# A change to a kernel

A Trainium2 kernel in raw Bass. Each change is traced through the code before it is run; then its result is given, and at the end why.

## The inputs

From the reference program:

~~~python
D_MODEL = 1024
BATCH = 1
SEQ = 512
DEPTH = 2
DEC_BATCH = 8
DEC_SEQ = 16
PAST_LEN = 512
CHUNK = 64
N_AB = (DEPTH + 1) // 2
N_ATT = DEPTH // 2
D_A = D_MODEL // 2
HEAD_A = 64
H_A = D_A // HEAD_A
DECAY_LORA = 64
AAA_LORA = 64
GATE_LORA = 128
A_COLS = 3 * D_A + DECAY_LORA + AAA_LORA + GATE_LORA
LNX_EPS = 64e-5
D_B = D_MODEL - D_A
GROUP_CH = 16
N_GROUPS = D_B // GROUP_CH
P_STATE = 64
AB_COLS = A_COLS + D_B
HEAD_DIM = 64
N_HEADS = D_MODEL // HEAD_DIM
N_KV = 4
GQ = N_HEADS // N_KV
WINDOW = 128
WIN_CHUNKS = WINDOW // CHUNK
WIN_BUF = min(WINDOW, PAST_LEN)
QKV_COLS = (N_HEADS + 2 * N_KV) * HEAD_DIM
SCALE = HEAD_DIM ** -0.5
D_FF = 4 * D_MODEL
RMS_EPS = 1e-6
kernel_name = 'hybrid_rwkv7_s5_swa_stream_step'
~~~

The reference program's inputs, by name, type and shape:

~~~text
x_prompt: float32 [1, 512, 1024]
x_sample: float32 [8, 16, 1024]
state_rwkv: float32 [1, 8, 8, 64, 64]
state_shift: float32 [1, 8, 1792]
state_ssm_re: float32 [1, 8, 32, 64]
state_ssm_im: float32 [1, 8, 32, 64]
cache_k: float32 [1, 8, 128, 4, 64]
cache_v: float32 [1, 8, 128, 4, 64]
norm_mix: float32 [2, 1024]
norm_ffn: float32 [2, 1024]
ab_w_in: float32 [1, 1024, 2304]
ab_mu: float32 [1, 1792]
rwkv_w0: float32 [1, 512]
rwkv_w2: float32 [1, 64, 512]
rwkv_a0: float32 [1, 512]
rwkv_a2: float32 [1, 64, 512]
rwkv_g2: float32 [1, 128, 512]
rwkv_k_k: float32 [1, 512]
rwkv_k_a: float32 [1, 512]
rwkv_r_k: float32 [1, 8, 64]
rwkv_lnx_w: float32 [1, 512]
rwkv_lnx_b: float32 [1, 512]
s5_lam_re: float32 [1, 32, 64]
s5_lam_im: float32 [1, 32, 64]
s5_log_dt: float32 [1, 32]
s5_b_re: float32 [1, 32, 64, 16]
s5_b_im: float32 [1, 32, 64, 16]
s5_c_re: float32 [1, 32, 16, 64]
s5_c_im: float32 [1, 32, 16, 64]
s5_d: float32 [1, 512]
s5_w_glu: float32 [1, 512, 512]
ab_w_out: float32 [1, 1024, 1024]
att_w_qkv: float32 [1, 1024, 1536]
att_q_norm: float32 [1, 64]
att_k_norm: float32 [1, 64]
att_sinks: float32 [1, 16]
att_w_out: float32 [1, 1024, 1024]
ffn_w1: float32 [2, 1024, 4096]
ffn_w2: float32 [2, 4096, 1024]
~~~

## The kernel

This version passes the check below. Parts that the changes do not touch are left out, as marked.

~~~python
from contextlib import ExitStack
import concourse.bass as bass
from concourse import mybir
F32 = mybir.dt.float32
F32R = mybir.dt.float32r
ALU = mybir.AluOpType
ACT = mybir.ActivationFunctionType
AX = mybir.AxisListType
P = 128
D = 1024
KT = D // P
NP_TOK, NB, ST = 512, 8, 16
T = NP_TOK + NB * ST
HALF = T // 2
NPAIR = 4
A_TILES = 14
ZW = 1 + NP_TOK + NB * (1 + ST)
CH = 64
NCH = NP_TOK // CH
L5 = 8
NC5 = T // L5
NCP = NP_TOK // L5
NPR5 = 16
SLOT = 2048
FF_TILES = 16
# ... lines 26 to 31 stand in the diff
N_IN, N_OUT, N_FF, N_QKV = 9, 4, 8, 6
SLOTS = N_IN + N_OUT + 4 * N_FF + N_QKV + N_OUT + 4 * N_FF
# ... lines 34 to 38 left out
IN_TILES = [12, 13, 14, 15, 16, 17, 0, 1, 4, 5, 8, 9, 2, 3, 6, 7, 10, 11]
# ... lines 40 to 52 left out
C_RST = C_M16 + 16
CST_COLS = C_RST + T
def hybrid_step(nc, xT, w, prm, cst, shift, w2a2, g2, wglu, bc5, h05, s0, ckT, cv, cko, cvo,
                y, o_shift, o_srw, o_prw, o_s5p, o_s5s, o_kv, o_ck, o_cv):
    with ExitStack() as ctx:
        def sb(name, shape, dt=F32, c=ctx):
            return c.enter_context(nc.sbuf_tensor(name, shape, dt))
        PS = ctx.enter_context(nc.psum_tensor("PS", [P, 8, 512], F32))
        X = sb("X", [P, KT, T])
        WR = sb("WR", [P, 2, SLOT])
        PR = sb("PR", [P, PRM_COLS])
        CS = sb("CS", [P, CST_COLS])
        SC = sb("SC", [P, 4, T])
        ZL = sb("ZL", [P, A_TILES, 1 + NB])
        HP = sb("HP", [P, 8])
        SK = sb("SK", [P, 24])
        KN = sb("KN", [P, 20])
# ... lines 70 to 76 stand in the diff
        with ExitStack() as c1:
            HH = sb("HH", [P, FF_TILES, T], F32R, c1)
# ... lines 79 to 81 left out
        XHB, XLB = HH[:, 0:KT], HH[:, KT:2 * KT]
        with ExitStack() as c3:
# ... lines 84 to 95 left out
            Z = sb("Z", [P, A_TILES, ZW], F32, c3)
            UF = sb("UF", [P, 4, L5, NC5], F32, c3)
            with ExitStack() as c4:
# ... lines 99 to 106 left out
                RHO = sb("RHO", [P, 4, NCP], F32, c4)
                HE = sb("HE", [P, 2, NPR5], F32, c4)
                HB = sb("HB", [P, 2, 3, NPR5, NB], F32, c4)
            XS, HS, GQ, GT = [UF[:, a].rearrange("p (i j) c -> p i j c", i=2) for a in range(4)]
            ET = SC[:, :, :].rearrange("p a c -> p (a c)")[:, 0:2 * NPR5 * NCP].rearrange("p (a b c) -> p a b c", a=2, b=NPR5)
            HS4 = TM[:, 0:2, 4 * NCP:8 * NCP].rearrange("p a (j c) -> p a j c", j=4)
# ... lines 113 to 119 stand in the diff
            TL, BO, O0 = SC[:, 0:2], [SC[:, 2], Z[:, 12, 0:T]], SC[:, 3]
            WG = WR[:, 0].rearrange("p (k c) -> p k c", k=4)
            GO = [Z[:, n, 0:T] for n in (13, 4, 8, 5)]
            GO5 = [g.rearrange("p (t c) -> p t c", t=L5) for g in GO]
            def RT(p):
                return Z[:, 4 + p, 0:T]
            def KAPPA(p):
                return Z[:, 8 + p, 0:T]
# ... lines 128 to 139 left out
        XF = X[:, :, :].rearrange("p k t -> p (k t)")
        UC = XF[:, 0:2560].rearrange("p (a g c) -> p a g c", a=4, g=8)
        CLA = XF[:, 2560:3712].rearrange("p (i j t c) -> p i j t c", i=2, j=4, t=L5 + 1)
        TOE = XF[:, 3712:4736].rearrange("p (g c) -> p g c", g=8)
        GS5 = XF[:, 4736:4864]
        BBP = XF[:, 4864:5120].rearrange("p (i j c) -> p i j c", i=2, j=4)
# ... lines 146 to 166 left out
        def LO(p):
            return Z[:, 4 + p, 0:T]
        def LC(p):
            return Z[:, 8 + p, 0:T]
# ... lines 171 to 174 left out
            return PR[:, PRM[name][0]:PRM[name][0] + PRM[name][1]]
        def cstt(i):
# ... lines 177 to 183 stand in the diff
        def half_mask(at):
            return CS[:, at:at + 64]
        def prompt_cols(ap2d):
            return ap2d[:, 0:NP_TOK].rearrange("p (c t) -> p t c", t=L5)
        def sample_cols(ap2d, h):
            return ap2d[:, NP_TOK:T].rearrange("p (b h t) -> p h t b", h=2, t=L5)[:, h]
        def sem(name):
            return ctx.enter_context(nc.semaphore(name))
        params_in, cst_in, rst_in = sem("params_in"), sem("cst_in"), sem("rst_in")
        x_in = [sem(f"x_in{k}") for k in range(KT)]
# ... lines 194 to 196 left out
        unit_done = sem("unit_done")
        unit_evac = sem("unit_evac")
        sq_added = sem("sq_added")
        sq_ready, norm_sum, rms_ready = sem("sq_ready"), sem("norm_sum"), sem("rms_ready")
        xn_hi, xn_lo = sem("xn_hi"), sem("xn_lo")
# ... lines 202 to 204 left out
        ud_out = [sem(f"ud_out{a}") for a in range(4)]
# ... lines 206 to 210 left out
        g5_done, gs5_evac, gd_out, toe_in = sem("g5_done"), sem("gs5_evac"), sem("gd_out"), sem("toe_in")
        xs_done, xs_evac, hs_ready = sem("xs_done"), sem("xs_evac"), sem("hs_ready")
        y5_done, g_sq, g_arg, g_tanh, g_out = sem("y5_done"), sem("g_sq"), sem("g_arg"), sem("g_tanh"), sem("g_out")
        glu_done, glu_tanh, glu_out = sem("glu_done"), sem("glu_tanh"), sem("glu_out")
        z_edge, zl_ready, lora_w_in, s0_in = sem("z_edge"), sem("zl_ready"), sem("lora_w_in"), sem("s0_in")
        srw_stored, prw_stored = sem("srw_stored"), sem("prw_stored")
        ln_inv, ln_spread, ln_scaled = sem("ln_inv"), sem("ln_spread"), sem("ln_scaled")
        rwkv_zeros, bonus_in = sem("rwkv_zeros"), sem("bonus_in")
# ... lines 219 to 224 stand in the diff
        tr_done, tok_ready, gram_done, gm_ready = sem("tr_done"), sem("tok_ready"), sem("gram_done"), sem("gm_ready")
        lv_done, u0_done, u0_ready = sem("lv_done"), sem("u0_done"), sem("u0_ready")
# ... lines 227 to 244 left out
        stored = sem("stored")
# ... lines 246 to 249 left out
            def o(ins):
                n[0] += 1
                ins.then_inc(s, 1)
                eng.wait_ge(s, n[0])
            return o
        stages, at = {}, 0
# ... lines 256 to 286 left out
            return ap2d[:, t0 * P:(t0 + n) * P].rearrange("p (i c k) -> p i c k", c=2, k=64)
        def group_banks(g, at):
# ... lines 289 to 299 stand in the diff
            return 4 if p == NPAIR - 1 else 6
        def active(l):
# ... lines 302 to 305 left out
        def _(sp):
            for k in range(KT):
                if k == 1:
                    sp.dma_start(PR[:, :], prm).then_inc(params_in, 16)
                    sp.dma_start(WR[:, 0], w[0]).then_inc(w_in[0], 16)
                sp.dma_start(X[:, k], xT[:, k]).then_inc(x_in[k], 16)
            sp.dma_start(CS[:, 0:C_RST], cst[:, 0:C_RST]).then_inc(cst_in, 16)
            sp.dma_start(WR[:, 1], w[1]).then_inc(w_in[1], 16)
            def load(i):
                for r in range(2):
                    sp.wait_ge(w_split, 4 * i + (2 * r - 2))
                    sp.dma_start(WR[:, r], w[bass.ds(2 * i + r, 1)].rearrange("a p c -> p (a c)")).then_inc(w_in[r], 16)
            def load_in(n):
                sp.wait_ge(w_split, 2 * n - 2)
                sp.dma_start(WR[:, n % 2], w[n]).then_inc(w_in[n % 2], 16)
            def toeplitz(j5):
                sp.wait_ge(gs5_evac, j5 + 1)
                sp.dma_start(GD[j5], GS5).then_inc(gd_out, 16)
                sp.wait_ge(gd_out, 16 * (j5 + 1))
                if j5 > 0:
                    sp.wait_ge(y5_done, j5)
                rows = GD[j5].rearrange("(g c) x -> c g x", c=16)
                for n in range(L5):
                    sp.dma_start(TOE[16 * (7 - n):16 * (8 - n), :, 16 * n:P], rows[:, :, 0:P - 16 * n]).then_inc(toe_in, 16)
# ... lines 330 to 341 left out
            sp.wait_ge(w_split, 2 * N_IN)
            sp.dma_start(WG, wglu).then_inc(glu_w_in, 16)
            for a in range(4):
                sp.wait_ge(g_out, a + 1)
                sp.dma_start(YD[a], UC[:, a].rearrange("p g c -> p (g c)")).then_inc(yd_out, 16)
                sp.wait_ge(yd_out, 16 * (a + 1))
            for a in range(4):
                rows = YD[a].rearrange("(t c) (g n) -> g c t n", c=16, g=8)
# ... lines 350 to 357 stand in the diff
            with sp.Fori((N_IN + 3) // 2, SLOTS // 2) as i:
                load(i)
            if SLOTS % 2:
                sp.wait_ge(w_split, 2 * (SLOTS - 2))
                sp.dma_start(WR[:, 0], w[SLOTS - 1]).then_inc(w_in[0], 16)
        @block.gpsimd
        def _(pool):
            def wslot(i):
                return w[i] if isinstance(i, int) else w[bass.ds(i, 1)].rearrange("a p c -> p (a c)")
            def split(r, k, reused):
                if reused:
                    pool.wait_ge(unit_done, 4 * k + (2 * r - 2))
# ... lines 370 to 375 left out
            def mix(tile, dst):
                zp = Z[:, tile, 1 + NP_TOK:ZW].rearrange("p (b t) -> p b t", b=NB)
                ds_ = dst[:, NP_TOK:T].rearrange("p (b t) -> p b t", b=NB)
                gt(dst[:, 0:NP_TOK], Z[:, tile, 0:NP_TOK], Z[:, tile, 1:1 + NP_TOK], S_)
                o(gt(ds_, zp[:, :, 0:ST], zp[:, :, 1:1 + ST], S_))
                o(gt(dst, dst, prm_col("mu", tile).broadcast_to((P, T)), M))
                gt(dst[:, 0:NP_TOK], dst[:, 0:NP_TOK], Z[:, tile, 1:1 + NP_TOK], A)
                return gt(ds_, ds_, zp[:, :, 1:1 + ST], A)
            def beta_kappa(p):
# ... lines 385 to 387 left out
                gt(KAPPA(p), RKV[:, 1], TP[:, 1], M).then_inc(bk_ready, 1)
            def masked(a, src):
                four = (P, 4, 2, 64)
# ... lines 391 to 402 stand in the diff
                    pool.wait_ge(tr_done, 5 * p + 5)
                    if p + 1 < NPAIR:
                        pool.wait_ge(bonus_ready, p + 1)
                        mix(4 + p + 1, RKV[:, 1]).then_inc(mixed, 1)
                        mix(p + 1, RKV[:, 0])
                        mix(8 + p + 1, RKV[:, 2]).then_inc(mixed, 1)
# ... lines 409 to 413 left out
                    if p + 1 < NPAIR:
# ... lines 415 to 423 left out
            pool.wait_ge(gh_done, 2 * NPAIR)
            pool.wait_ge(ro_done, NPAIR)
# ... lines 426 to 432 left out
        def _(pe):
# ... lines 434 to 441 left out
            def xn_wait(n):
                def wait(k):
                    pe.wait_ge(xn_hi, n * KT + k + 1)
                    pe.wait_ge(xn_lo, n * KT + k + 1)
# ... lines 446 to 467 left out
            def slot(name, i, u, xh, xl, kt, first=None, between=None):
# ... lines 469 to 473 left out
                for j in range(2):
# ... lines 475 to 493 left out
                    if not between:
                        last.then_inc(unit_done, 1)
# ... lines 496 to 502 left out
            def s5_transposes(j5):
                pe.wait_ge(m1t_ready, j5 + 1)
                if j5 > 0:
                    pe.wait_ge(gs5_evac, j5)
                    pe.wait_ge(xs_evac, 2 * j5)
# ... lines 508 to 511 left out
            def s5_ends(j5):
                pe.wait_ge(u_relayout[j5], 16 * L5)
                pe.wait_ge(m1_ready, 2 * j5 + 2)
                for ri in range(2):
# ... lines 516 to 520 left out
                    last.then_inc(xs_done, 1)
            def s5_kernel(j5):
                pe.wait_ge(cl_ready, j5 + 1)
                pe.wait_ge(bbp_ready, j5 + 1)
                pe.wait_ge(xs_evac, 2 * j5 + 1)
                for j in range(4):
                    for ri in range(2):
                        last = mm(PS[32 * j:32 * j + 32, 4, 0:P], BBP[:, ri, j],
                                  CL(j5)[:, ri, j, 0:L5].rearrange("p t c -> p (t c)"), start=(ri == 0), stop=(ri == 1))
                last.then_inc(g5_done, 1)
            def s5_y(j5, j):
# ... lines 532 to 536 left out
                for g in range(2):
                    q, out = slice(64 * g, 64 * g + 64), PS[:, 6 + g, j * NC5:(j + 1) * NC5]
                    mm(out, TOE[:, 2 * j + g], UC[:, j5, 4 * g + j], start=True, stop=False)
                    for ri in range(2):
                        last = mm(out, CL(j5)[q, ri, j, 1:1 + L5].rearrange("p t c -> p (t c)"), HS[q, ri, j],
# ... lines 542 to 560 stand in the diff
                pe.wait_ge(*((bonus_ready, j + 2) if j + 1 < NPAIR else (ab_out, j)))
                for k in range(4):
# ... lines 563 to 572 left out
                return last
            def wa(p, low):
# ... lines 575 to 580 stand in the diff
                    pe.wait_ge(wa_act, 2 * p + 1)
                if p > 1 and low == 1:
# ... lines 583 to 588 stand in the diff
                for t in range(5):
                    last = mm(PS[:, kk_bank(p), 2 * t:2 * t + 2], TP[:, 4, t * P:(t + 1) * P], BD[:, 0:P:64],
# ... lines 591 to 600 left out
            def ln_mean(p):
                if p + 2 < NPAIR:
                    pe.wait_ge(wa_act, 2 * (p + 2) + 1)
# ... lines 604 to 621 left out
            def gate(p):
                pe.wait_ge(ln_scaled, p + 1)
                if p + 2 < NPAIR:
                    pe.wait_ge(b_ready, p + 3)
                pe.wait_ge(g2_in, 16)
                halves(ln_bank(p), G2[:, p * P:(p + 1) * P], TL[:, 1]).then_inc(ln_sum, 1)
            def bonus(p):
# ... lines 629 to 634 stand in the diff
            QUADS = [(c, hh) for c in range(2) for hh in range(2)]
            def half(x):
                return slice(64 * x, 64 * x + 64)
# ... lines 638 to 666 left out
            def gram(p, g):
                n = len(GROUPS[g])
                for i, t in enumerate(GROUPS[g]):
                    for a, x in enumerate((BETA, KAPPA(p))):
                        for c, hh in QUADS:
                            at, tok = 256 * i + P * a, slice(t * P + 64 * c, t * P + 64 * c + 64)
# ... lines 673 to 683 left out
            def values_in(p):
# ... lines 685 to 689 left out
                for t in range(5):
                    for hh in range(2):
                        at, gm = P * (t % 4) + 64 * hh, gm_at(t, hh, 2)
# ... lines 693 to 696 left out
            def level_x(p, l):
                for g in active(l):
                    pe.wait_ge(*((tt_first, 3 * p + g + 1) if l == 0 else (tt_ready, lvn(p, l - 1, g) + 1)))
                    for i, t in enumerate(GROUPS[g]):
                        for hh in range(2):
                            at, gm, t0 = P * i + 64 * hh, gm_at(t, hh, 0), tt_at(t, 0, hh)
# ... lines 703 to 706 left out
            def level_t(p, l):
                for g in active(l):
                    pe.wait_ge(xm_ready, lvn(p, l, g) + 1)
                    for i, t in enumerate(GROUPS[g]):
                        for hh in range(2):
                            xm, t1 = xm_at(t, hh), tt_at(t, 1, hh)
                            if l + 1 < LEVELS[g]:
                                at = 256 * i + 64 * hh
# ... lines 715 to 717 left out
                            at = 256 * i + P + 64 * hh
# ... lines 719 to 722 left out
            def tile_au(p, g):
                pe.wait_ge(tt_ready, lvn(p, LEVELS[g] - 1, g) + 1)
                pe.wait_ge(u0_ready, p + 1)
                for i, t in enumerate(GROUPS[g]):
                    for hh in range(2):
                        at, t1 = 256 * i + P * hh, tt_at(t, 1, hh)
# ... lines 729 to 738 left out
            def tile_gh(p, g):
                pe.wait_ge(au_ready, 3 * p + g + 2)
                reads(p, g)
                for i, t in enumerate(GROUPS[g]):
                    at, ah = 256 + 64 * i, 384 + 64 * i
# ... lines 744 to 790 left out
            def front(p):
                pe.wait_ge(bk_ready, 2 * (p + 1))
                pe.wait_ge(feat_ready, p + 1)
                if p > 0:
# ... lines 795 to 811 stand in the diff
                    by_token(p, i)
                    step(3 + i)
# ... lines 814 to 821 left out
            def middle(p):
                nxt, prev = p + 1 < NPAIR, p > 0
# ... lines 824 to 850 left out
                if nxt:
                    bonus(p + 1)
                level_t(p, 4)
            def end(p):
# ... lines 855 to 859 left out
                sample_h(p)
# ... lines 861 to 868 stand in the diff
                for p in range(NPAIR):
# ... lines 870 to 872 left out
                for c in range(1, NCH):
                    chain(NPAIR - 1, c)
                outputs(NPAIR - 1)
                ln_mean(NPAIR - 1)
# ... lines 877 to 880 left out
            def value_rows(lo, hi):
                pe.wait_ge(unit_evac, unit0("qkv") + 4)
# ... lines 883 to 894 left out
            def query_sums(p):
                pe.wait_ge(qk_sq, 2 * p + 4)
                for m in range(2):
                    for t in range(5):
                        at = 10 * m + 2 * t
                        last = mm(PS[:, 2, at:at + 2], SC[:, m, t * P:(t + 1) * P], BD[:, 0:P:64], start=True, stop=True)
                last.then_inc(qk_sum, 1)
            def query_back(p):
                pe.wait_ge(qk_inv, 2 * p + 2)
                if p < 3:
                    pe.wait_ge(unit_evac, unit0("qkv") + 2 * p + 7)
# ... lines 906 to 908 left out
            def scores(i):
# ... lines 910 to 915 left out
                if t < 4:
                    pe.wait_ge(unit_evac, unit0("qkv") + 2 * kv + 6)
# ... lines 918 to 1063 left out
        def _(act):
# ... lines 1065 to 1093 left out
            def u_in(a):
                if a == 0:
                    act.wait_ge(xn_lo, KT)
                    act.wait_ge(sq_ready, KT)
                act.wait_ge(ud_out[a], 16)
                rows = UD[a].rearrange("(g c) (t n) -> t c g n", c=16, t=L5)
                for t in range(L5):
                    act.dma_start(UC[16 * (7 - t):16 * (8 - t), a], rows[t]).then_inc(u_relayout[a], 16)
# ... lines 1102 to 1121 left out
            def ends(j5):
                if j5 > 0:
                    act.wait_ge(hs_ready, j5)
                else:
                    act.wait_ge(ud_out[0], 16)
                fn(RHO[:, :, 1:NCP], S5[:, 10, 4 * j5:4 * j5 + 4].unsqueeze(2).broadcast_to((P, 4, NCP - 1)), ACT.Copy)
                for ri in range(2):
                    act.wait_ge(xs_done, 2 * j5 + ri + 1)
                    fn(XS[:, ri].rearrange("p j c -> p (j c)"), PS[:, 4 + ri, 0:4 * NC5], ACT.Copy).then_inc(xs_evac, 1)
            def gelu_square(j5):
                act.wait_ge(y5_done, j5 + 1)
                if j5 > 0:
                    act.wait_ge(g_arg, j5)
                else:
                    act.wait_ge(ud_out[2], 16)
                fn(GQ.rearrange("p i j c -> p i (j c)"), PS[:, 6:8, 0:4 * NC5], ACT.Square, scale=GELU_ROOT).then_inc(g_sq, 1)
            def gelu_tanh(j5):
                act.wait_ge(g_arg, j5 + 1)
                if j5 > 0:
                    act.wait_ge(g_out, j5)
                else:
                    act.wait_ge(ud_out[3], 16)
                fn(GT.rearrange("p i j c -> p (i j c)"), GQ.rearrange("p i j c -> p (i j c)"), ACT.Tanh,
                   scale=GELU_C).then_inc(g_tanh, 1)
            def low_ranks():
                act.wait_ge(mixed, 1)
# ... lines 1148 to 1150 left out
            def in_stage():
                u_out(0)
                u_in(0)
                u_out(1)
                u_in(1)
# ... lines 1156 to 1158 left out
                ends(0)
                transposed_powers(1)
# ... lines 1161 to 1201 stand in the diff
            def low_rank(p, low):
                act.wait_ge(wa_done, 2 * p + low + 1)
                fn(h2(TP[:, 2 + low]), halves(wa_bank(p, low)), ACT.Tanh, bias=HP[:, 4 * low + p:4 * low + p + 1],
                   scale=0.5).then_inc(wa_act, 1)
            def kk_root(p):
                act.wait_ge(kk_sum, p + 1)
                fn(KN[:, 0:10], PS[:, kk_bank(p), 0:10], ACT.Sqrt).then_inc(kk_norm, 1)
            def decays(p):
                act.wait_ge(cs_ready, p + 1)
                fn(TP[:, 0], TP[:, 0], ACT.Exp)
                o(fn(TP[:, 2], TP[:, 1], ACT.Exp))
                fn(TP[:, 1], TP[:, 1], ACT.Exp, scale=-1.0).then_inc(decay_exp, 1)
# ... lines 1214 to 1217 left out
            def tile_au(p, at, g):
                t0, n = GROUPS[g][0], len(GROUPS[g])
                act.wait_ge(au_done, 3 * p + at + 1)
# ... lines 1221 to 1235 left out
            def tiles(p):
# ... lines 1237 to 1255 left out
                if nxt:
                    low_rank(p + 1, 1)
                    kk_root(p + 1)
                if prev:
                    finish_sd(p - 1)
                if nxt:
                    decays(p + 1)
# ... lines 1263 to 1265 left out
                glu(p)
                tile_o0(p)
# ... lines 1268 to 1275 stand in the diff
                act.wait_ge(srw_stored, 16 * NPAIR)
                act.wait_ge(prw_stored, 16 * NPAIR)
                act.wait_ge(oo_done, NPAIR)
                for k in (4, 5, 6, 7, 0, 1):
                    ab_high(k)
                finish_sq(NPAIR - 1)
                ab_high(2)
                finish_sd(NPAIR - 1)
                ab_high(3)
            def ab_high(k):
                if k < 4:
                    act.wait_ge(ab_out, k + 1)
                    fn(XHB[:, k], Z[:, k, 0:T], ACT.Copy).then_inc(xn_hi, 1)
# ... lines 1289 to 1295 left out
            def hidden(name, hidx):
                u0, b = unit0(name), FF_TILES * hidx
                if hidx % 2 == 1:
                    act.wait_ge(unit_done, u0)
                act.wait_ge(unit_evac, u0)
                with act.Fori(0, FF_TILES // 2) as i:
                    for j in range(2):
                        act.wait_ge(unit_evac, 2 * i + (u0 + j + 1))
# ... lines 1304 to 1306 left out
            def square(m):
                u0, t = unit0("qkv"), NORM_TILES[m]
                act.wait_ge(unit_evac, u0 + QKV_TILES.index(t) + 1)
# ... lines 1310 to 1419 left out
        def _(dve):
# ... lines 1421 to 1435 left out
            def rstd(L):
                dve.wait_ge(rms_ready, L + 1)
                o(v.reciprocal(RSTD, RSTD))
            def evac_in(u):
                dve.wait_ge(unit_done, u + 1)
                tile, bank = IN_TILES[u], {2: 6, 3: 4}.get(u, 2 * (u % 2))
                ps, c0 = [PS[:, bank, 0:HALF], PS[:, bank + 1, 0:HALF]], NP_TOK - HALF
# ... lines 1443 to 1448 left out
                else:
                    uf, c5 = UF[:, tile - A_TILES], HALF // L5
# ... lines 1451 to 1511 left out
            def s5_inputs():
                s = [S5[:, i] for i in range(16)]
                o(ts(s[11], PW[:, 0, :, 1], -1.0, None, A))
                ni, lr, li = PW[:, 1, :, 1], s[1], prm_cols("lim")
                tt(s[12], lr, lr, M)
                o(tt(s[13], li, li, M))
                o(tt(s[12], s[12], s[13], A))
                o(v.reciprocal(s[12], s[12]))
                tt(s[13], s[11], lr, M)
                o(tt(s[14], ni, li, M))
                o(tt(s[13], s[13], s[14], A))
                tt(s[14], ni, lr, M)
                o(tt(s[15], s[11], li, M))
                o(tt(s[14], s[14], s[15], S_))
                tt(s[13], s[13], s[12], M)
                o(tt(s[14], s[14], s[12], M))
                yield
                dve.wait_ge(s5_in, 32)
                coef = [s[13].unsqueeze(2).broadcast_to((P, NPR5, 16)), s[14].unsqueeze(2).broadcast_to((P, NPR5, 16))]
                cmul([(BB[:, 0], BB[:, 1], ident)], coef, [BC[:, 0], BC[:, 1]], tmps((NPR5, 16)))
                v.engine_nop().then_inc(bb_ready, 1)
                yield
            def s5_turns():
                s = [S5[:, i] for i in range(16)]
                for _ in range(3):
                    cmul([(s[9], s[8], ident)], [s[9], s[8]], [s[9], s[8]], tmps((NPR5,)))
                v.memset(ET[:, 0, :, 0:1], 1.0)
                v.memset(ET[:, 1, :, 0:1], 0.0)
                v.tensor_copy(ET[:, 0, :, 1], s[9])
                o(v.tensor_copy(ET[:, 1, :, 1], s[8]))
                yield
                for k in (1, 2, 4, 8, 16, 32):
                    n = min(k, NCP - 1 - k)
                    b = [ET[:, ri, :, k:k + 1].broadcast_to((P, NPR5, n)) for ri in range(2)]
                    cmul([(ET[:, 0, :, k + 1:k + 1 + n], ET[:, 1, :, k + 1:k + 1 + n], ident)],
                         [ET[:, ri, :, 1:1 + n] for ri in range(2)], b, tmps((NPR5, n)))
                    yield
            def s5_powers(j5):
                pr = slice(4 * j5, 4 * j5 + 4)
                if j5 > 0:
                    dve.wait_ge(m1_transposed, 2 * j5)
                shape = (P, 4, L5, 16)
                a = [PW[:, ri, pr, 0:L5].unsqueeze(3).broadcast_to(shape) for ri in range(2)]
                b = [BB[:, ri, pr].unsqueeze(2).broadcast_to(shape) for ri in range(2)]
                t = tmps((4, L5, 16))
                m1t = [M1T[:, ri].rearrange("p j (k c) -> p j k c", c=16) for ri in range(2)]
                tt(t[0], a[0], b[0], M)
                tt(t[1], a[1], b[1], M)
                tt(t[2], a[0], b[1], M)
                o(tt(t[3], a[1], b[0], M))
                tt(m1t[0], t[0], t[1], S_)
                tt(m1t[1], t[2], t[3], A).then_inc(m1t_ready, 1)
                dve.wait_ge(m1t_ready, j5 + 1)
            def s5_outs(j5):
                pr = slice(4 * j5, 4 * j5 + 4)
                shape = (P, 4, L5 + 1, 16)
                a = [PW[:, ri, pr].unsqueeze(3).broadcast_to(shape) for ri in range(2)]
                b = [BC[:, 2 + ri, pr].unsqueeze(2).broadcast_to(shape) for ri in range(2)]
                t = tmps((4, L5 + 1, 16))
                tt(t[0], a[0], b[0], M)
                tt(t[1], a[1], b[1], M)
                tt(t[2], a[0], b[1], M)
                o(tt(t[3], a[1], b[0], M))
                if j5 > 1:
                    dve.wait_ge(y5_done, j5 - 1)
                n = 4 * (L5 + 1) * 16
                tt(CL(j5)[:, 0].rearrange("p j t c -> p (j t c)"), TM[:, 0, 0:n], TM[:, 1, 0:n], S_)
                stt(CL(j5)[:, 1].rearrange("p j t c -> p (j t c)"), TM[:, 2, 0:n], -1.0, TM[:, 3, 0:n], M, S_).then_inc(cl_ready, 1)
                dve.wait_ge(cl_ready, j5 + 1)
            def s5_kernel(j5):
                dve.wait_ge(g5_done, j5 + 1)
                if j5 > 0:
                    dve.wait_ge(gd_out, 16 * j5)
                stt(GS5[:, 0:16], MASK16, prm_col("d5", j5), PS[:, 4, 0:16], M, A)
                v.tensor_copy(GS5[:, 16:P], PS[:, 4, 16:P]).then_inc(gs5_evac, 1)
# ... lines 1587 to 1601 left out
            def s5_states(j5):
                pr = slice(4 * j5, 4 * j5 + 4)
                both = (P, 2, 4, NCP)
                dve.wait_ge(xs_evac, 2 * j5 + 2)
# ... lines 1606 to 1618 left out
                if j5 > 0:
                    dve.wait_ge(y5_done, j5)
                for ri, op in ((0, S_), (1, A)):
                    tt(HS[:, ri, :, 1:NCP], a[:, ri, :, 0:NCP - 1], HS4[:, 1 - ri, :, 0:NCP - 1], op)
                    tt(HE[:, ri, pr], a[:, ri, :, NCP - 1], HS4[:, 1 - ri, :, NCP - 1], op)
                s5_samples(j5)
                v.engine_nop().then_inc(hs_ready, 1)
            def mix(tile, dst):
                zp = Z[:, tile, 1 + NP_TOK:ZW].rearrange("p (b t) -> p b t", b=NB)
                ds_ = dst[:, NP_TOK:T].rearrange("p (b t) -> p b t", b=NB)
                tt(dst[:, 0:NP_TOK], Z[:, tile, 0:NP_TOK], Z[:, tile, 1:1 + NP_TOK], S_)
                o(tt(ds_, zp[:, :, 0:ST], zp[:, :, 1:1 + ST], S_))
# ... lines 1631 to 1643 stand in the diff
                stt(gq, gq, 1.0, PS[:, 6:8, 0:4 * NC5], A, M).then_inc(g_arg, 1)
            def gelu_out(j5):
# ... lines 1646 to 1716 stand in the diff
            def decay_sums(p):
                T1, T2, T3 = [TP[:, a] for a in range(3)]
                dve.wait_ge(wa_act, 2 * p + 1)
                if p > 0:
                    dve.wait_ge(bk_ready, 2 * p)
                else:
                    dve.wait_ge(rst_in, 16)
                o(ts(T1, T3, 1.0, -0.5 * EXPM05, A, M))
                o(v.tensor_tensor_scan(T2, RST, T1, 0.0, M, A))
                tt(T1, T2, T1, S_).then_inc(cs_ready, 1)
            def rates(p):
# ... lines 1728 to 1733 stand in the diff
                o(stt(K, BETA, 1.0, K, A, M))
            def bonus_terms(p):
                stt(BO[p % 2], RKV[:, 0], prm_col("r_k", p), RKV[:, 1], M, M).then_inc(bonus_in, 1)
            def kk_inverse(p):
                dve.wait_ge(kk_norm, p + 1)
                o(ts(KN[:, 0:10], KN[:, 0:10], 1e-12, None, ALU.max))
                o(v.reciprocal(KN[:, 0:10], KN[:, 0:10]))
                v.tensor_copy(TP[:, 4].rearrange("p (a c) -> p a c", c=64),
                              KN[:, 0:10].unsqueeze(2).broadcast_to((P, 10, 64))).then_inc(kk_inv, 1)
            def kk_scale(p):
                T4, T5, bank = TP[:, 3], TP[:, 4], kk_back_bank(p)
                dve.wait_ge(kk_spread, p + 1)
                o(tt(T5, PS[:, bank:bank + 2, :].rearrange("p a c -> p (a c)")[:, 0:T], KAPPA(p), M))
                tt(T4, T5, T4, M).then_inc(b_ready, 1)
            def reads_in(p):
                T1, T3, T5 = TP[:, 0], TP[:, 2], TP[:, 4]
                if p == 0:
                    dve.wait_ge(rwkv_zeros, 1)
                dve.wait_ge(decay_exp, p + 1)
                five = lambda ap: ap.rearrange("p (a t) -> p a t", a=5)
                stt(ARS[p % 2][:, :, 0], five(T5), -1.0, five(T1), M, M)
                o(tt(ARS[p % 2][:, :, 1], five(RKV[:, 0]), five(T3), M))
                v.tensor_copy(PEND[:, p % 2, 0:NCH], T3[:, CH - 1:NP_TOK:CH])
                v.tensor_copy(PEND[:, p % 2, NCH:NCH + NB], T3[:, NP_TOK + ST - 1:T:ST]).then_inc(feat_ready, 1)
            def bonus(p):
                dve.wait_ge(bonus_sum, p + 1)
                tt(h2(BO[p % 2]), halves(bonus_bank(p)), h2(RKV[:, 2]), M).then_inc(bonus_ready, 1)
# ... lines 1761 to 1778 left out
                o(tt(LC(p), LC(p), BO[p % 2], A))
# ... lines 1780 to 1785 stand in the diff
                mask = cstt(C_PS if g < 2 else C_SS)
# ... lines 1787 to 1841 left out
            def sample_gs(p, a):
# ... lines 1843 to 1845 left out
                at = (256, 0)[a]
# ... lines 1847 to 1863 left out
            def front(p):
                def steps(*cs):
# ... lines 1866 to 1879 left out
            def middle(p):
# ... lines 1881 to 1910 left out
                if nxt:
                    bonus(p + 1)
            def end(p):
# ... lines 1914 to 1921 left out
                sample_gs(p, 1)
# ... lines 1923 to 1935 stand in the diff
                    end(p)
                for c in range(1, NCH):
                    chain(NPAIR - 1, c)
                finish_1(NPAIR - 1)
                for k in (4, 5, 6, 7, 0, 1):
                    ab_low(k)
                finish_2(NPAIR - 1)
                ab_low(2)
                finish_3(NPAIR - 1)
                finish_4(NPAIR - 1)
                finish_5(NPAIR - 1)
                ab_low(3)
            def ab_low(k):
                dve.wait_ge(xn_hi, KT + AB_ORDER.index(k) + 1)
                if k < 4:
                    tt(XLB[:, k], Z[:, k, 0:T], XHB[:, k].bitcast(F32), S_).then_inc(xn_lo, 1)
                else:
                    hi = XHB[:, k].bitcast(F32)
# ... lines 1954 to 1957 left out
                    last.then_inc(xn_lo, 1)
            def add_tiles(name, L):
                dve.wait_ge(unit_evac, unit0(name))
                for k in range(KT):
                    u = unit0(name) + k
                    dve.wait_ge(unit_done, u + 1)
                    xk = h2(X[:, k])
                    if name == "out" or k == 0:
                        dve.wait_ge(x_in[k], 32)
                    else:
                        dve.wait_ge(x_in[k], 48)
                    tt(xk, halves(2 * (k % 2)), xk, A).then_inc(unit_evac, 1)
                    norm_low(L, NORM_AT[L], k)
            def add_halves_norm(name, L):
                u0 = unit0(name)
                dve.wait_ge(unit_evac, u0)
                for k in range(KT):
                    for j in range(2):
                        dve.wait_ge(unit_done, u0 + 2 * k + j + 1)
                        xk = X[:, k, j * HALF:(j + 1) * HALF]
                        tt(xk, PS[:, 2 * j, 0:HALF], xk, A).then_inc(unit_evac, 1)
                    norm_low(L, NORM_AT[L], k)
            def add_halves(name):
                u0 = unit0(name)
                dve.wait_ge(unit_evac, u0)
# ... lines 1983 to 2068 left out
            def out_low(i):
                dve.wait_ge(o_hi, i + 1)
                ps, dst = o_tiles(i, XLB)
                _, hi = o_tiles(i, XHB)
# ... lines 2073 to 2117 left out
            steps = s5_scalars()
# ... lines 2119 to 2138 left out
def constants():
    import numpy as np
    r, c = np.arange(P)[:, None], np.arange(P)[None, :]
    tiles = [r == c, r >= 0 * c, r // 64 == c // 64]
# ... lines 2143 to 2155 left out
    return np.concatenate(tiles, axis=1).astype(np.float32)
def cols(a):
    return a.reshape(-1, P).T
def kernel(**inputs):
# ... lines 2160 to 2206 left out
    arrays = dict(
        xT=tok.T.reshape(KT, P, T).transpose(1, 0, 2), w=w, prm=prm, cst=constants(), shift=shift,
# ... lines 2209 to 2234 left out
~~~

## The check

Each version is built for the chip and then run in the instruction-level simulator with its race detector on. The run must end, and the outputs must be finite and agree with the reference within bounds. A version can fail by a data race, a semaphore race, a deadlock, NaN or inf, wrong values, a read of memory that it has not written, or a refusal by the build. The simulator fills memory that was never written with NaN and refuses most reads of bytes that still belong to an earlier tile.

## Change 1, to the kernel above

~~~diff
--- before.py
+++ after.py
@@ -26,6 +26,7 @@
 KEYS = 80
 EXPM05 = 0.6065306597126334
 GELU_C = 0.7978845608028654
+LORA_AT = ((17, 30), (17, 48))
 GELU_ROOT = 0.044715 ** 0.5
 TWO_PI_HI, TWO_PI_LO = 6.28125, 0.0019353071795864769
 ROUND = 12582912.0
@@ -70,7 +71,7 @@
         with ExitStack() as c0:
             GM = sb("GM", [P, 5 * 512], F32, c0)
             TT = sb("TT", [P, 5 * 256], F32, c0)
-            W2 = sb("W2", [P, 512], F32, c0)
+            sb("PAD0", [P, 2304], F32, c0)
             AR2 = sb("AR2", [P, 5, 2, P], F32, c0)
         WH = sb("WH", [P, 2, SLOT], F32R)
         WL = sb("WL", [P, 2, SLOT], F32R)
@@ -113,7 +114,7 @@
             with ExitStack() as c5:
                 G2 = sb("G2", [P, 512], F32, c5)
                 TM3 = sb("TM3", [P, 3, 4, P], F32, c5)
-                sb("PAD", [P, 512], F32, c5)
+                W2 = sb("W2", [P, 512], F32, c5)
                 RKV = sb("RKV", [P, 3, T], F32, c5)
                 TP = sb("TP", [P, 5, T], F32, c5)
                 BETA = sb("BETA", [P, T], F32, c5)[:, :]
@@ -177,7 +178,7 @@
             return CS[:, i * P:(i + 1) * P]
         IDN, ONES, BD = cstt(C_ID), cstt(C_ONE), cstt(C_BD)
         I64 = CS[:, C_I64:C_I64 + 64]
-        RST = CS[:, C_RST:C_RST + T]
+        RST = XF[:, 2560:2560 + T]
         RSTD = CS[:, C_RST:C_RST + T]
         ROWM = CS[:, C_ROW:C_ROW + 4]
         MASK16 = CS[:, C_M16:C_M16 + 16]
@@ -219,6 +220,7 @@
         mixed, lora_act, wa_done, wa_act = sem("mixed"), sem("lora_act"), sem("wa_done"), sem("wa_act")
         kk_sq, kk_sum, kk_norm = sem("kk_sq"), sem("kk_sum"), sem("kk_norm")
         kk_inv, kk_spread, b_ready, bk_ready = sem("kk_inv"), sem("kk_spread"), sem("b_ready"), sem("bk_ready")
+        r_mixed = sem("r_mixed")
         pool_seq, g2_in = sem("pool_seq"), sem("g2_in")
         cs_ready, decay_exp, feat_ready = sem("cs_ready"), sem("decay_exp"), sem("feat_ready")
         bonus_sum, bonus_ready = sem("bonus_sum"), sem("bonus_ready")
@@ -289,11 +291,11 @@
             n = len(GROUPS[g])
             return PS[:, BANK[g]:BANK[g] + 2, at:at + 64 * n].rearrange("p c (i k) -> p i c k", k=64)
         def wa_bank(p, low):
-            return 2 * low if p == 0 else 6
+            return 4 if p == 0 else 6
         def kk_bank(p):
             return 5 if p == 0 else 7
         def kk_back_bank(p):
-            return 0 if p == 0 else 6
+            return 4 if p == 0 else 6
         def bonus_bank(p):
             return 2 if p == 0 else 6
         def ln_bank(p):
@@ -350,8 +352,11 @@
                 for g in range(8):
                     sp.dma_start(UF[16 * g:16 * g + 16, a], rows[g]).then_inc(y_relayout[a], 16)
             for k in range(KT):
-                sp.dma_start(X[:, k], xT[:, k]).then_inc(x_in[k], 16)
+                if k != 4:
+                    sp.dma_start(X[:, k], xT[:, k]).then_inc(x_in[k], 16)
             sp.wait_ge(glu_done, 4)
+            sp.wait_ge(cs_ready, NPAIR)
+            sp.dma_start(X[:, 4], xT[:, 4]).then_inc(x_in[4], 16)
             sp.dma_start(WR[:, 0], w[N_IN + 1]).then_inc(w_in[0], 16)
             sp.wait_ge(w_split, 2 * N_IN + 2)
             sp.dma_start(WR[:, 1], w[N_IN + 2]).then_inc(w_in[1], 16)
@@ -391,12 +396,10 @@
                 return gt(TM3[:, a].rearrange("p b (h k) -> p b h k", h=2), src.unsqueeze(1).broadcast_to(four),
                           ROWM.unsqueeze(2).unsqueeze(3).broadcast_to(four), M).then_inc(um_ready, 1)
             def rwkv():
-                pool.wait_ge(mixed, 2)
-                mix(0, RKV[:, 0])
-                mix(8, RKV[:, 2]).then_inc(mixed, 1)
-                pool.wait_ge(y5_done, 4)
-                pool.wait_ge(stored, 16 * 5)
-                pool.wait_ge(mixed, 3)
+                pool.wait_ge(unit_evac, 7)
+                pool.wait_ge(xs_done, 8)
+                mix(0, RKV[:, 0]).then_inc(r_mixed, 1)
+                pool.wait_ge(unit_done, 2 * N_IN)
                 nc.gpsimd.memset(SG[:, 0], 0.0).then_inc(rwkv_zeros, 1)
                 beta_kappa(0)
                 for p in range(NPAIR):
@@ -542,19 +545,6 @@
                                   start=False, stop=(ri == 1))
                 if j == 3:
                     last.then_inc(y5_done, 1)
-            S5_AT = {(7, 3): (s5_transposes, 0), (7, 27): (s5_ends, 0), (8, 12): (s5_kernel, 0), (8, 48): (s5_transposes, 1),
-                     (9, 45): (s5_ends, 1), (10, 33): (s5_kernel, 1), (12, 9): (s5_transposes, 2), (12, 18): (s5_ends, 2),
-                     (13, 39): (s5_kernel, 2), (14, 18): (s5_transposes, 3), (14, 39): (s5_ends, 3), (15, 30): (s5_kernel, 3)}
-            for j5, at in enumerate(((10, 18), (13, 15), (15, 15), (17, 15))):
-                for j in range(4):
-                    S5_AT[at[0], at[1] + 9 * j] = (s5_y, j5, j)
-            def beside(i):
-                def part(n):
-                    at = (2 * i + (n - 1) // 48, (n - 1) % 48 + 1)
-                    if at in S5_AT:
-                        step, *what = S5_AT[at]
-                        step(*what)
-                return part
             def glu(j):
                 if j == 0:
                     pe.wait_ge(glu_w_in, 16)
@@ -575,6 +565,10 @@
                 if p == 0 and low == 0:
                     pe.wait_ge(lora_act, 2)
                     pe.wait_ge(lora_w_in, 16)
+                    pe.wait_ge(gs5_evac, 4)
+                    pe.wait_ge(xs_evac, 8)
+                if p == 0 and low == 1:
+                    pe.wait_ge(wa_act, 1)
                 if p > 0 and low == 0:
                     pe.wait_ge(u0_ready, p)
                 if p > 0 and low == 1:
@@ -583,6 +577,20 @@
                     pe.wait_ge(oc_ready, p - 1)
                 r = slice(64 * low, 64 * low + 64)
                 halves(wa_bank(p, low), W2[r, p * P:(p + 1) * P], TL[r, 0]).then_inc(wa_done, 1)
+            S5_AT = {(7, 3): (s5_transposes, 0), (7, 27): (s5_ends, 0), (8, 12): (s5_kernel, 0), (8, 48): (s5_transposes, 1),
+                     (9, 45): (s5_ends, 1), (10, 33): (s5_kernel, 1), (12, 9): (s5_transposes, 2), (12, 18): (s5_ends, 2),
+                     (13, 39): (s5_kernel, 2), (14, 18): (s5_transposes, 3), (14, 39): (s5_ends, 3), (15, 30): (s5_kernel, 3)}
+            for j5, at in enumerate(((10, 18), (13, 15), (15, 15), (17, 9))):
+                for j in range(4):
+                    S5_AT[at[0], at[1] + 9 * j] = (s5_y, j5, j)
+            S5_AT[LORA_AT[0]], S5_AT[LORA_AT[1]] = (wa, 0, 0), (wa, 0, 1)
+            def beside(i):
+                def part(n):
+                    at = (2 * i + (n - 1) // 48, (n - 1) % 48 + 1)
+                    if at in S5_AT:
+                        step, *what = S5_AT[at]
+                        step(*what)
+                return part
             def kk(p):
                 pe.wait_ge(kk_sq, p + 1)
                 pe.wait_ge(wa_act, 2 * p + 2)
@@ -629,6 +637,8 @@
                 pe.wait_ge(bonus_in, p + 1)
                 if p > 0:
                     pe.wait_ge(b_ready, p + 1)
+                else:
+                    pe.wait_ge(unit_evac, 2 * N_IN)
                 if p > 1:
                     pe.wait_ge(ab_out, p - 1)
                 halves(bonus_bank(p), BD, BO[p % 2]).then_inc(bonus_sum, 1)
@@ -795,17 +805,19 @@
                     pe.wait_ge(gh_ready, 2 * p)
                     pe.wait_ge(gs_ready, 2 * p)
                     pe.wait_ge(se_ready, p)
-                else:
-                    pe.wait_ge(bonus_ready, 1)
                 def step(c):
                     if p > 0:
                         chain(p - 1, c)
                 by_token(p, 0)
                 step(1)
+                if p == 0:
+                    pe.wait_ge(unit_evac, 2 * N_IN - 1)
                 gram(p, 0)
                 step(2)
                 by_token(p, 1)
                 step(3)
+                if p == 0:
+                    pe.wait_ge(bonus_ready, 1)
                 gram(p, 1)
                 step(4)
                 for i in range(2, 5):
@@ -861,8 +873,6 @@
                 outputs_in(p)
                 sample_end(p)
             def rwkv():
-                wa(0, 0)
-                wa(0, 1)
                 kk(0)
                 kk_back(0)
                 bonus(0)
@@ -1161,41 +1171,42 @@
                 u_out(3)
                 inputs_apart(1)
                 ends(1)
+                u_in(2)
                 gelu_square(0)
                 gelu_tanh(0)
                 inputs_apart(2)
-                u_in(2)
+                u_in(3)
                 transposed_powers(2)
                 ends(2)
                 gelu_square(1)
                 gelu_tanh(1)
-                u_in(3)
                 transposed_powers(3)
                 ends(3)
                 inputs_apart(3)
                 gelu_square(2)
                 gelu_tanh(2)
-                gelu_square(3)
-                gelu_tanh(3)
-                act.wait_ge(unit_evac, 2 * N_IN)
                 act.dma_start(W2[:, :], w2a2).then_inc(lora_w_in, 16)
                 act.dma_start(RST, cst[:, C_RST:CST_COLS]).then_inc(rst_in, 16)
                 act.wait_ge(hs_ready, 4)
                 act.dma_start(o_s5p, HE[:, :, :]).then_inc(stored, 16)
                 act.dma_start(o_s5s, HB[:, :, 2]).then_inc(stored, 16)
-                act.wait_ge(zl_ready, 1)
-                act.dma_start(o_shift, ZL[:, :, :]).then_inc(stored, 16)
                 low_ranks()
                 squares(0)
                 low_rank(0, 0)
                 low_rank(0, 1)
+                decays(0)
+                kk_root(0)
+                gelu_square(3)
+                gelu_tanh(3)
+                act.wait_ge(zl_ready, 1)
+                act.dma_start(o_shift, ZL[:, :, :]).then_inc(stored, 16)
             def glu(j):
                 act.wait_ge(glu_done, j + 1)
                 fn(h2(GO[j]), halves(6), ACT.Tanh, scale=0.25).then_inc(glu_tanh, 1)
             def squares(p):
                 act.wait_ge(mixed, 2 * p + 2)
                 if p == 0:
-                    act.wait_ge(stored, 16 * 5)
+                    act.wait_ge(stored, 16 * 4)
                 else:
                     act.wait_ge(feat_ready, p)
                 fn(TP[:, 4], RKV[:, 1], ACT.Square, scale=prm_col("k_k", p)).then_inc(kk_sq, 1)
@@ -1268,8 +1279,6 @@
                 act.wait_ge(se_ready, p + 1)
                 act.dma_start(o_srw[p], SRO[:, :, :]).then_inc(srw_stored, 16)
             def rwkv():
-                kk_root(0)
-                decays(0)
                 for p in range(NPAIR):
                     tiles(p)
                 state_out(NPAIR - 1)
@@ -1631,13 +1640,19 @@
                 stt(dst[:, 0:NP_TOK], dst[:, 0:NP_TOK], prm_col("mu", tile), Z[:, tile, 1:1 + NP_TOK], M, A)
                 return stt(ds_, ds_, prm_col("mu", tile), zp[:, :, 1:1 + ST], M, A)
             def mix_first():
-                dve.wait_ge(unit_evac, 2 * N_IN)
-                v.tensor_copy(ZL[:, :, 0:1], Z[:, :, NP_TOK:NP_TOK + 1])
-                o(v.tensor_copy(ZL[:, :, 1:1 + NB], Z[:, :, 1 + NP_TOK:ZW].rearrange("p a (b t) -> p a b t", b=NB)[:, :, :, ST]))
-                v.engine_nop().then_inc(zl_ready, 1)
                 mix(12, TL[:, 0])
                 mix(13, TL[:, 1]).then_inc(mixed, 1)
                 mix(4, RKV[:, 1]).then_inc(mixed, 1)
+                mix(8, RKV[:, 2]).then_inc(mixed, 1)
+            def last_columns(u):
+                tiles = slice(IN_TILES[u], IN_TILES[u] + 1) if u else slice(0, A_TILES)
+                dve.wait_ge(unit_evac, u + 1 if u else 2 * N_IN - 2)
+                v.tensor_copy(ZL[:, tiles, 0:1], Z[:, tiles, NP_TOK:NP_TOK + 1])
+                last = v.tensor_copy(ZL[:, tiles, 1:1 + NB],
+                                     Z[:, tiles, 1 + NP_TOK:ZW].rearrange("p a (b t) -> p a b t", b=NB)[:, :, :, ST])
+                o(last)
+                if u == 2 * N_IN - 1:
+                    v.engine_nop().then_inc(zl_ready, 1)
             def gelu_arg(j5):
                 dve.wait_ge(g_sq, j5 + 1)
                 gq = GQ.rearrange("p i j c -> p i (j c)")
@@ -1646,71 +1661,6 @@
                 dve.wait_ge(g_tanh, j5 + 1)
                 stt(UC[:, j5].rearrange("p (i j) c -> p i (j c)", i=2), GT.rearrange("p i j c -> p i (j c)"), 1.0,
                     PS[:, 6:8, 0:4 * NC5], A, M).then_inc(g_out, 1)
-            def in_stage(steps):
-                tables, inputs, turns = steps, s5_inputs(), s5_turns()
-                dve.wait_ge(xn_lo, KT)
-                v.memset(TOE[:, :, :], 0.0)
-                o(v.memset(BBP[:, :, :, :], 0.0))
-                next(tables)
-                rstd(0)
-                next(tables)
-                next(tables)
-                evac_in(0)
-                next(turns)
-                next(tables)
-                evac_in(1)
-                evac_in(2)
-                next(inputs)
-                next(inputs)
-                next(turns)
-                next(turns)
-                next(turns)
-                evac_in(3)
-                evac_in(4)
-                s5_outs(0)
-                s5_powers(0)
-                evac_in(5)
-                next(turns)
-                next(turns)
-                evac_in(6)
-                s5_powers(1)
-                next(turns)
-                dve.wait_ge(ud_out[1], 16)
-                o(v.memset(HS[:, :, :, 0:1], 0.0))
-                o(v.memset(RHO[:, :, 0:1], 0.0))
-                evac_in(7)
-                s5_kernel(0)
-                evac_in(8)
-                s5_states(0)
-                s5_outs(1)
-                s5_powers(2)
-                evac_in(9)
-                s5_kernel(1)
-                gelu_arg(0)
-                gelu_out(0)
-                evac_in(10)
-                s5_states(1)
-                evac_in(11)
-                s5_powers(3)
-                evac_in(12)
-                s5_outs(2)
-                s5_kernel(2)
-                gelu_arg(1)
-                evac_in(13)
-                s5_states(2)
-                evac_in(14)
-                gelu_out(1)
-                s5_outs(3)
-                s5_kernel(3)
-                gelu_arg(2)
-                gelu_out(2)
-                evac_in(15)
-                s5_states(3)
-                gelu_arg(3)
-                evac_in(16)
-                gelu_out(3)
-                evac_in(17)
-                mix_first()
             def glu(j):
                 dve.wait_ge(glu_tanh, j + 1)
                 stt(GO[j], GO[j], 1.0, UF[:, j].rearrange("p t c -> p (t c)"), A, M).then_inc(glu_out, 1)
@@ -1728,6 +1678,8 @@
                 K, T4 = RKV[:, 1], TP[:, 3]
                 dve.wait_ge(wa_act, 2 * p + 2)
                 dve.wait_ge(mixed, 2 * p + 3)
+                if p == 0:
+                    dve.wait_ge(r_mixed, 1)
                 o(ts(T4, T4, 0.5, 0.5, M, A))
                 ts(KAPPA(p), K, prm_col("k_k", p), None, M)
                 o(ts(BETA, T4, -1.0, prm_col("k_a", p), A, M))
@@ -1780,6 +1732,81 @@
             def finish_5(p):
                 dve.wait_ge(ln_sum, 3 * p + 3)
                 tt(Z[:, p, 0:T].rearrange("p (h t) -> p h t", h=2), halves(ln_bank(p)), h2(LC(p)), M).then_inc(ab_out, 1)
+            def in_stage(steps):
+                tables, inputs, turns = steps, s5_inputs(), s5_turns()
+                dve.wait_ge(xn_lo, KT)
+                v.memset(TOE[:, :, :], 0.0)
+                o(v.memset(BBP[:, :, :, :], 0.0))
+                next(tables)
+                rstd(0)
+                next(tables)
+                next(tables)
+                evac_in(0)
+                next(turns)
+                next(tables)
+                evac_in(1)
+                evac_in(2)
+                next(inputs)
+                next(inputs)
+                evac_in(3)
+                next(turns)
+                next(turns)
+                next(turns)
+                evac_in(4)
+                s5_powers(0)
+                evac_in(5)
+                s5_outs(0)
+                evac_in(6)
+                next(turns)
+                next(turns)
+                evac_in(7)
+                s5_powers(1)
+                next(turns)
+                dve.wait_ge(ud_out[1], 16)
+                o(v.memset(HS[:, :, :, 0:1], 0.0))
+                o(v.memset(RHO[:, :, 0:1], 0.0))
+                s5_kernel(0)
+                evac_in(8)
+                s5_states(0)
+                s5_outs(1)
+                s5_powers(2)
+                evac_in(9)
+                s5_kernel(1)
+                gelu_arg(0)
+                gelu_out(0)
+                evac_in(10)
+                s5_states(1)
+                evac_in(11)
+                s5_powers(3)
+                evac_in(12)
+                s5_outs(2)
+                s5_kernel(2)
+                gelu_arg(1)
+                evac_in(13)
+                s5_states(2)
+                evac_in(14)
+                gelu_out(1)
+                s5_outs(3)
+                s5_kernel(3)
+                gelu_arg(2)
+                gelu_out(2)
+                evac_in(15)
+                s5_states(3)
+                mix_first()
+                last_columns(0)
+                decay_sums(0)
+                evac_in(16)
+                rates(0)
+                bonus_terms(0)
+                last_columns(16)
+                evac_in(17)
+                last_columns(17)
+                kk_inverse(0)
+                kk_scale(0)
+                reads_in(0)
+                bonus(0)
+                gelu_arg(3)
+                gelu_out(3)
             def tile_gm(p, g):
                 n = len(GROUPS[g])
                 dve.wait_ge(gram_done, 3 * p + g + 1)
@@ -1923,13 +1950,6 @@
                 sample_state(p)
                 glu(p)
             def rwkv():
-                decay_sums(0)
-                rates(0)
-                bonus_terms(0)
-                kk_inverse(0)
-                kk_scale(0)
-                reads_in(0)
-                bonus(0)
                 for p in range(NPAIR):
                     front(p)
                     middle(p)
~~~

### Trace

1. Hunks in order.
   - `LORA_AT` is added.
   - `W2` leaves the block under WH/WL; `PAD0` of 2304 floats takes its place, so `AR2` moves.
   - `W2` replaces `PAD` in c5.
   - `RST` moves to `XF[:, 2560:3200]`.
   - Semaphore `r_mixed` is added.
   - `wa_bank(0)` and `kk_back_bank(0)` become bank 4.
   - SP reloads `X[:, 4]` late.
   - Pool `rwkv` gets new waits and loses its mix of tile 8.
   - The `S5_AT` table moves below `wa`; the last `s5_y` group starts at 9, and the two `wa` calls go into unit 17.
   - `bonus` and `front` on PE get changed waits.
   - ACT's stage is reordered.
   - DVE's `mix_first` is split, `last_columns` is new, and the pair-0 head moves into `in_stage`.

2. Space under WH/WL. Old block: 2560 + 1280 + 512 + 1280 = 5632 floats. New: 2560 + 1280 + 2304 + 1280 = 7424, and WH + WL hold 2 × 4096 = 8192. `AR2` now spans 6144..7424, inside WL slot 1 (6144..8192). `reads_in(0)` comes after `evac_in(17)`, which needs all 18 units done, so a write to `AR2` there cannot meet a unit's read. Closed.

3. `W2` in c5 starts at float 512 + 1536 = 2048 and ends at 2560, the old `PAD` bytes, so c5 does not grow. It lies over c4 buffers whose declarations (lines 99 to 106) are left out. The load follows `gelu_tanh(2)`, hence y5_done 3 and g_arg 3, but precedes `act.wait_ge(hs_ready, 4)`. Whether DVE still uses those bytes in `s5_states(3)` depends on the left-out lines. Left open, no finding.

4. `RST`. With T = 640, floats 2560..3200 are exactly `X[:, 4]`, inside `CLA` (2560..3712). `s5_outs` waits `y5_done, j5 - 1`, which fits two alternating buffers with `CL(2)` in CLA. Is CLA still read at the load? ACT has passed `gelu_square(2)`, which waits y5_done 3, so `s5_y(2)` is finished. `decay_sums(0)` waits `rst_in, 16`. The refill of X[4] waits `cs_ready, NPAIR`, incremented after the fourth scan. `add_tiles("out")` waits `x_in[k], 32`, and X[4] has exactly those two loads by then. Closed.

5. SP order. It waits glu_done 4, then cs_ready 4. In the visible loops the fourth decay sum does not wait on later SP loads, so the added wait makes no visible cycle.

6. Banks. `wa(0, 0)` writes banks 4 and 5 after `gs5_evac, 4` and `xs_evac, 8`, the last readers of the S5 results there. `wa(0, 1)` waits wa_act 1, so ACT has read the first result. `kk` waits `wa_act, 2 * p + 2`. `kk_back` into bank 4 depends on kk_inv, which comes after kk_norm, so ACT's read of bank 5 is over. `bonus(0)` in bank 2 waits unit_evac 18; `gram(0, 0)` waits unit_evac 17, unit 16 having banks 0 and 1. The banks of `by_token` are left out; banks 6 and 7 stay busy until `gelu_out(3)`.

7. Could a `wa` inside unit 17 hang? `wa(0, 0)` at (17, 30) needs lora_act 2, W2 and mixed 1. DVE reaches `mix_first` after `evac_in(15)` and `s5_states(3)`, which need y5_done 3 at (15, 42) and xs_evac 8, all earlier on PE. Then `squares(0)` needs mixed 2 and stored 64; `low_rank(0, 0)` raises wa_act to 1; DVE's `decay_sums(0)` needs just that and precedes `evac_in(16)`. Unit 17 uses banks 2 and 3, freed by unit 15's evacuation. `wa(0, 1)` at (17, 48) is n = 96 for slot 8; the caller of `part` is left out, though (8, 48) is used already. No visible cycle.

8. Counts. `mixed` gets 1 after tile 13, 2 after tile 4, 3 after tile 8, all on DVE; `rates(0)` needs 3 and r_mixed 1. Pool's `mix(0, ...)` reads Z tile 0, which is `IN_TILES[6]`, so unit_evac 7 covers it. `stored` was awaited at 80 with o_shift included; o_shift now follows `squares(0)` on ACT, so 64 is the matching count.

9. Reordered S5 work. The `turns` calls are 1 + 3 + 2 + 1 = 7 in both versions, and `tables` and `inputs` keep 4 and 2. `s5_powers(1)` after `evac_in(7)` needs the transposes at (7, 3), whose m1t_ready 1 comes from `s5_powers(0)` before `evac_in(5)`. `s5_kernel(0)` needs g5_done at (8, 12), with `s5_outs(0)` long done. The four waits in `u_in` are met by `u_out` calls already issued. Closed.

10. Late GELU. ACT's `gelu_square(3)` comes after `kk_root(0)`, and DVE's `gelu_arg(3)` after `bonus(0)`. PE's `kk`, `kk_back` and `bonus` need no g_out 4 in the printed lines. Closed.

11. `last_columns(0)`. With u = 0, `tiles` is `slice(0, A_TILES)`, tiles 0..13, and the wait is `2 * N_IN - 2` = 16. It reads `Z[:, tiles, NP_TOK:NP_TOK + 1]` and the last column of each sample. Who has written these for all fourteen tiles? Sixteen evacuations cover `IN_TILES[0..15]`: 12 to 17, 0, 1, 4, 5, 8, 9, 2, 3, 6, 7. Tiles 10 and 11 are entries 16 and 17, evacuated by `evac_in(16)` and `evac_in(17)`, both later on the same queue. Column 512 of tiles 10 and 11, and the sample ends, are therefore unwritten under that name.

12. Could another writer have filled them? The printed aliases of Z (`GO`, `RT`, `KAPPA`, `LO`, `LC`, `BO[1]`) are used after this point and touch tiles 10 and 11 only through later pairs. `KAPPA(0)` is tile 8. The old `mix_first` waited `2 * N_IN` before the same copy, so it never read early. A filler in the left-out lines is possible but not shown; the edge columns that mixing needs are at the token starts, not the ends.

13. Does the later repair matter? `last_columns(16)` and `last_columns(17)` copy tiles 10 and 11 again before zl_ready, so o_shift stores right values. The output is clean, yet the earlier `tensor_copy` has still read bytes filled with NaN. The check names a read of unwritten memory as a failure in itself.

14. Weighing. The certain event on every schedule is DVE's read of Z tiles 10 and 11 in `last_columns(0)`, met before `evac_in(16)`. The W2 overlay and the `by_token` banks are only possible faults. The forecast is a stop at that read of unwritten memory, with doubt because the copied NaN is overwritten before any store.

Verdict before the run: it reads memory that it has not written, or goes out of bounds (chance of passing: 33 in 100).

### Result

The version read memory that it had not written, or went out of bounds.

~~~text
RuntimeError: Attempt to read data for sbuf tensor Z (id: 36) accessed memory that's partially uninitialized
~~~

## Trying a fix

Step 11 found it: the message's "sbuf tensor Z", "partially uninitialized", fits `last_columns(0)` reading tiles 10 and 11 of `slice(0, A_TILES)`. The repair must limit that call to tiles 0 to 9 and 12 to 13; the late calls already copy 10 and 11.

~~~diff
--- before.py
+++ after.py
@@ -1646,9 +1646,10 @@
                 mix(8, RKV[:, 2]).then_inc(mixed, 1)
             def last_columns(u):
-                tiles = slice(IN_TILES[u], IN_TILES[u] + 1) if u else slice(0, A_TILES)
+                parts = [slice(IN_TILES[u], IN_TILES[u] + 1)] if u else [slice(0, 10), slice(12, A_TILES)]
                 dve.wait_ge(unit_evac, u + 1 if u else 2 * N_IN - 2)
-                v.tensor_copy(ZL[:, tiles, 0:1], Z[:, tiles, NP_TOK:NP_TOK + 1])
-                last = v.tensor_copy(ZL[:, tiles, 1:1 + NB],
-                                     Z[:, tiles, 1 + NP_TOK:ZW].rearrange("p a (b t) -> p a b t", b=NB)[:, :, :, ST])
+                for tiles in parts:
+                    v.tensor_copy(ZL[:, tiles, 0:1], Z[:, tiles, NP_TOK:NP_TOK + 1])
+                    last = v.tensor_copy(ZL[:, tiles, 1:1 + NB],
+                                         Z[:, tiles, 1 + NP_TOK:ZW].rearrange("p a (b t) -> p a b t", b=NB)[:, :, :, ST])
                 o(last)
                 if u == 2 * N_IN - 1:
~~~

Every tile in the two slices has been evacuated when `unit_evac` reaches 16, and `last_columns(16)` and `last_columns(17)` supply tiles 10 and 11 before `zl_ready`. The semaphore counts stay as they were, with one `o(last)` per call. The remaining risk is a fault that the stop hid: the bytes under `W2`, the banks of `by_token`, or the late GELU, which rest partly on left-out lines. That risk is real, but the printed waits look complete. Chance of passing: 71 in 100.

The patched version passed the check.

The pass confirms the cause and cures the fault: the first call no longer reads tiles 10 and 11, and the late calls still fill them before `zl_ready`. No wait was added and no overlap of the change is given up; the first call now issues four copies instead of two. The lines left open for `W2` and `by_token` brought no failure here, and the patched version was not run on a chip.

## Why change 1 failed

The deciding rule, that a read of unwritten memory fails, is the check's, confirmed by the message. Before the change, `dve.wait_ge(unit_evac, 2 * N_IN)` stood in front of the same copies. By the printed code a chip would not be harmed here (not run): `last_columns(16)` and `last_columns(17)` recopy both tiles before `zl_ready`, which the `o_shift` store waits for.

The trace in hindsight. Step 11 decided it, with the right cause; step 13 rightly added that the early copies are overwritten before the store.

Step 7 is false in "DVE's `decay_sums(0)` needs just that": for pair 0 it also waits `rst_in, 16`. The conclusion survives, because ACT issues that load before `low_ranks()`. The same step leans on `(8, 48)`, but that is n = 48 of slot 4 and does not show that `part` is called with n = 96. The pass of the patched version shows it, since `low_rank(0, 1)` waits for `wa_done` 2.

Step 3 (the `W2` overlay) and step 6 (the `by_token` banks) stayed open on left-out lines. Step 4's placing of `CL(2)` in `CLA` is a guess too. The patched version keeps all these lines, so the check found no fault in them; for the chip that settles nothing.

To carry over. When a read over many tiles is moved ahead of some of their writes, list which tiles the lowered wait count covers in the order of the writes, and compare that list with the slice that is read. The check refuses the read even if a later copy overwrites the result.
